# Filler matmuls on the tensor engine in the layer-1 opening and before the expert loop

A Trainium2 kernel in raw Bass, reviewed for correctness before it was run.

## The reference

~~~python
import math
import jax, jax.numpy as jnp
from jax import lax
import numpy as np
D_MODEL = 1024
BATCH = 1
SEQ = 128
DEPTH = 2
DEC_BATCH = 1
DEC_SEQ = 512
PAST_LEN = 128
GRID_W = 64
D_CONV = 512
CONV_WIDTH = 31
N_HEADS = 4
HEAD_DIM = 64
V_DIM = 2 * HEAD_DIM
D_QK = N_HEADS * 2 * HEAD_DIM
D_ATTN = N_HEADS * V_DIM
D_MIX = D_CONV + D_ATTN
D_IN = 2 * D_CONV + 2 * D_QK + D_ATTN
N_EXPERTS = 16
EC_FACTOR = 2
D_EXPERT = 1024
ROPE_BASE = 10000.0
ROPE_AXIS = HEAD_DIM // 2
EPS = 1e-6
Q_BLOCK = 128
kernel_name = "hymba_conformer_diffattn_ec_dit_step"
def rms_norm(x, g):
    x32 = x.astype(jnp.float32)
    y = x32 * lax.rsqrt(jnp.mean(x32 * x32, axis=-1, keepdims=True) + EPS)
    return y.astype(x.dtype) * g
def modulation(cvec, w_mod, b_mod):
    m = jax.nn.silu(cvec) @ w_mod + b_mod
    return jnp.split(m, 6, axis=-1)
def axial_rope_tables(T):
    rows = T // GRID_W
    row = jnp.repeat(jnp.arange(rows, dtype=jnp.float32), GRID_W)
    col = jnp.tile(jnp.arange(GRID_W, dtype=jnp.float32), rows)
    inv = ROPE_BASE ** (-jnp.arange(0, ROPE_AXIS, 2, dtype=jnp.float32) / ROPE_AXIS)
    ar = row[:, None] * inv
    ac = col[:, None] * inv
    shp = (1, T, 1, 1, ROPE_AXIS // 2)
    return (jnp.cos(ar).reshape(shp), jnp.sin(ar).reshape(shp),
            jnp.cos(ac).reshape(shp), jnp.sin(ac).reshape(shp))
def rotate_half_pairs(x, cos, sin):
    n = x.shape[-1] // 2
    x1, x2 = x[..., :n], x[..., n:]
    cos = cos.astype(x.dtype)
    sin = sin.astype(x.dtype)
    return jnp.concatenate([x1 * cos - x2 * sin, x2 * cos + x1 * sin], axis=-1)
def apply_axial_rope(x, rope):
    cos_r, sin_r, cos_c, sin_c = rope
    return jnp.concatenate([rotate_half_pairs(x[..., :ROPE_AXIS], cos_r, sin_r),
                            rotate_half_pairs(x[..., ROPE_AXIS:], cos_c, sin_c)], axis=-1)
def diff_attention(q, k, v, lam):
    B, S = q.shape[0], q.shape[1]
    nb = S // Q_BLOCK
    qb = q.reshape(B, nb, Q_BLOCK, N_HEADS, 2, HEAD_DIM).transpose(1, 0, 2, 3, 4, 5)
    scale = HEAD_DIM ** -0.5
    def one_block(qi):
        s = jnp.einsum('bqhcd,bkhcd->bchqk', qi, k).astype(jnp.float32) * scale
        p = jax.nn.softmax(s, axis=-1)
        a = p[:, 0] - lam * p[:, 1]
        return jnp.einsum('bhqk,bkhv->bqhv', a.astype(v.dtype), v)
    o = lax.map(one_block, qb)
    return o.transpose(1, 0, 2, 3, 4).reshape(B, S, N_HEADS, V_DIM)
def conv_module(a, g, conv_w, conv_b, ln_g, ln_b):
    u = a * jax.nn.sigmoid(g)
    u = lax.conv_general_dilated(
        u, conv_w[:, None, :].astype(u.dtype), window_strides=(1,),
        padding=[(CONV_WIDTH // 2, CONV_WIDTH // 2)],
        dimension_numbers=('NWC', 'WIO', 'NWC'), feature_group_count=D_CONV) + conv_b
    u32 = u.astype(jnp.float32)
    mu = jnp.mean(u32, axis=-1, keepdims=True)
    var = jnp.mean((u32 - mu) ** 2, axis=-1, keepdims=True)
    un = ((u32 - mu) * lax.rsqrt(var + EPS)).astype(u.dtype) * ln_g + ln_b
    return jax.nn.silu(un)
def expert_choice(h, w_router, w_gate, w_up, w_down):
    B, T, D = h.shape
    C = EC_FACTOR * T // N_EXPERTS
    aff = jax.nn.softmax(jnp.einsum('btd,de->bte', h, w_router).astype(jnp.float32), axis=-1)
    gsel, idx = lax.top_k(aff.transpose(0, 2, 1), C)
    xs = jax.vmap(lambda hb, ib: hb[ib])(h, idx)
    hid = jax.nn.silu(jnp.einsum('becd,edf->becf', xs, w_gate)) * jnp.einsum('becd,edf->becf', xs, w_up)
    ye = jnp.einsum('becf,efd->becd', hid, w_down) * gsel[..., None].astype(h.dtype)
    return jax.vmap(lambda yb, ib: jnp.zeros((T, D), yb.dtype).at[ib.reshape(-1)].add(yb.reshape(-1, D)))(ye, idx)
def trunk_layer(x, cvec, layer_idx, rope, ctx_k, ctx_v, norm1_g, w_mod, b_mod, w_in, conv_w, conv_b,
                conv_ln_g, conv_ln_b, lambda_q1, lambda_k1, lambda_q2, lambda_k2, subln_g, w_out,
                norm2_g, w_router, w_gate, w_up, w_down):
    B, T, _ = x.shape
    sh1, sc1, g1, sh2, sc2, g2 = modulation(cvec, w_mod, b_mod)
    h = rms_norm(x, norm1_g) * (1 + sc1) + sh1
    z = h @ w_in
    conv_a, conv_g, q, k, v = jnp.split(
        z, [D_CONV, 2 * D_CONV, 2 * D_CONV + D_QK, 2 * D_CONV + 2 * D_QK], axis=-1)
    q = q.reshape(B, T, N_HEADS, 2, HEAD_DIM)
    k = k.reshape(B, T, N_HEADS, 2, HEAD_DIM)
    v = v.reshape(B, T, N_HEADS, V_DIM)
    if rope is None:
        keys, vals = k, v
    else:
        q = apply_axial_rope(q, rope)
        keys = jnp.concatenate([apply_axial_rope(k, rope), ctx_k.astype(k.dtype)], axis=1)
        vals = jnp.concatenate([v, ctx_v.astype(v.dtype)], axis=1)
    lam_init = 0.8 - 0.6 * math.exp(-0.3 * layer_idx)
    lam = (jnp.exp(jnp.sum(lambda_q1.astype(jnp.float32) * lambda_k1.astype(jnp.float32)))
           - jnp.exp(jnp.sum(lambda_q2.astype(jnp.float32) * lambda_k2.astype(jnp.float32))) + lam_init)
    o = diff_attention(q, keys, vals, lam)
    o = rms_norm(o, subln_g) * (1.0 - lam_init)
    mix = jnp.concatenate([conv_module(conv_a, conv_g, conv_w, conv_b, conv_ln_g, conv_ln_b),
                           o.reshape(B, T, D_ATTN)], axis=-1)
    x = x + g1 * (mix @ w_out)
    h2 = rms_norm(x, norm2_g) * (1 + sc2) + sh2
    x = x + g2 * expert_choice(h2, w_router, w_gate, w_up, w_down)
    return x, k, v
def setup_inputs(seed: int = 0) -> dict:
    key = jax.random.key(seed)
    ks = jax.random.split(key, 32)
    def nrm(k, shape, scale):
        return jax.random.normal(k, shape, jnp.float32) * scale
    gain = lambda k, shape: 1.0 + nrm(k, shape, 0.01)
    return {
        "x_prompt": nrm(ks[0], (BATCH, SEQ, D_MODEL), 1.0),
        "x_sample": nrm(ks[1], (DEC_BATCH, DEC_SEQ, D_MODEL), 1.0),
        "c": nrm(ks[2], (DEC_BATCH, D_MODEL), 1.0),
        "cache_k": nrm(ks[3], (DEC_BATCH, DEPTH, PAST_LEN, N_HEADS, 2, HEAD_DIM), 1.0),
        "cache_v": nrm(ks[4], (DEC_BATCH, DEPTH, PAST_LEN, N_HEADS, V_DIM), 1.0),
        "c_ctx": nrm(ks[5], (D_MODEL,), 1.0),
        "norm1_g": gain(ks[6], (DEPTH, D_MODEL)),
        "w_mod": nrm(ks[7], (DEPTH, D_MODEL, 6 * D_MODEL), 0.5 * D_MODEL ** -0.5),
        "b_mod": nrm(ks[8], (DEPTH, 6 * D_MODEL), 0.02),
        "w_in": nrm(ks[9], (DEPTH, D_MODEL, D_IN), D_MODEL ** -0.5),
        "conv_w": nrm(ks[10], (DEPTH, CONV_WIDTH, D_CONV), CONV_WIDTH ** -0.5),
        "conv_b": nrm(ks[11], (DEPTH, D_CONV), 0.02),
        "conv_ln_g": gain(ks[12], (DEPTH, D_CONV)),
        "conv_ln_b": nrm(ks[13], (DEPTH, D_CONV), 0.02),
        "lambda_q1": nrm(ks[14], (DEPTH, HEAD_DIM), 0.1),
        "lambda_k1": nrm(ks[15], (DEPTH, HEAD_DIM), 0.1),
        "lambda_q2": nrm(ks[16], (DEPTH, HEAD_DIM), 0.1),
        "lambda_k2": nrm(ks[17], (DEPTH, HEAD_DIM), 0.1),
        "subln_g": gain(ks[18], (DEPTH, V_DIM)),
        "w_out": nrm(ks[19], (DEPTH, D_MIX, D_MODEL), D_MIX ** -0.5),
        "norm2_g": gain(ks[20], (DEPTH, D_MODEL)),
        "w_router": nrm(ks[21], (DEPTH, D_MODEL, N_EXPERTS), D_MODEL ** -0.5),
        "w_gate": nrm(ks[22], (DEPTH, N_EXPERTS, D_MODEL, D_EXPERT), D_MODEL ** -0.5),
        "w_up": nrm(ks[23], (DEPTH, N_EXPERTS, D_MODEL, D_EXPERT), D_MODEL ** -0.5),
        "w_down": nrm(ks[24], (DEPTH, N_EXPERTS, D_EXPERT, D_MODEL), D_EXPERT ** -0.5),
        "final_norm_g": gain(ks[25], (D_MODEL,)),
    }
def reference(x_prompt, x_sample, c, cache_k, cache_v, c_ctx, norm1_g, w_mod, b_mod, w_in, conv_w,
              conv_b, conv_ln_g, conv_ln_b, lambda_q1, lambda_k1, lambda_q2, lambda_k2, subln_g,
              w_out, norm2_g, w_router, w_gate, w_up, w_down, final_norm_g):
    rope = axial_rope_tables(x_sample.shape[1])
    c_ctx_vec = c_ctx[None, None, :]
    c_lat = c[:, None, :]
    xp, xs = x_prompt, x_sample
    new_k, new_v = [], []
    for l in range(DEPTH):
        w = (norm1_g[l], w_mod[l], b_mod[l], w_in[l], conv_w[l], conv_b[l], conv_ln_g[l], conv_ln_b[l],
             lambda_q1[l], lambda_k1[l], lambda_q2[l], lambda_k2[l], subln_g[l], w_out[l], norm2_g[l],
             w_router[l], w_gate[l], w_up[l], w_down[l])
        xp, kp, vp = trunk_layer(xp, c_ctx_vec, l, None, None, None, *w)
        new_k.append(kp)
        new_v.append(vp)
        xs, _, _ = trunk_layer(xs, c_lat, l, rope, cache_k[:, l], cache_v[:, l], *w)
    y_prompt = rms_norm(xp, final_norm_g)
    y_sample = rms_norm(xs, final_norm_g)
    new_cache_k = jnp.stack(new_k, axis=1)
    new_cache_v = jnp.stack(new_v, axis=1)
    return (y_prompt, y_sample, new_cache_k, new_cache_v)
_drawn_inputs = setup_inputs
def setup_inputs(seed=0):
    import zlib
    import numpy as np
    out = dict(_drawn_inputs(seed))
    spreads = {}
    factors = {'norm1_g': 5.74,
     'conv_b': 6.766,
     'conv_ln_g': 8.0,
     'conv_ln_b': 8.0,
     'lambda_k2': 2.717,
     'subln_g': 8.0,
     'norm2_g': 6.4,
     'final_norm_g': 5.554}
    for name, (base, spread) in spreads.items():
        noise = np.random.default_rng([zlib.crc32(name.encode()), seed]).standard_normal(out[name].shape)
        drawn = base * np.exp(spread * noise) if base else spread * noise
        out[name] = __import__('jax').numpy.asarray(drawn.astype(out[name].dtype))
    for name, factor in factors.items():
        out[name] = (out[name] * factor).astype(out[name].dtype)
    return out
~~~

## The kernel before

This version passed the check below.

Parts that the change does not touch are left out, as marked.

~~~python
import math
from contextlib import ExitStack
import numpy as np
import concourse.bass as bass
from concourse import mybir
D = 1024
DEPTH = 2
N_CTX, N_LAT, PAST = 128, 512, 128
N_TOK = N_CTX + N_LAT
H, HD = 4, 64
VD = 2 * HD
D_CONV, TAPS = 512, 31
GRID_W = 64
ROPE_BASE, ROPE_AXIS = 10000.0, HD // 2
EXPERTS, D_EXP = 16, 1024
CAP_CTX, CAP_LAT = 2 * N_CTX // EXPERTS, 2 * N_LAT // EXPERTS
CAP = CAP_LAT + CAP_CTX
EPS = 1e-6
P = 128
KD = D // P
TILES = N_TOK // P
CH = D_CONV // P
HALO = TAPS // 2
U_LEN = HALO + N_CTX + HALO + N_LAT + HALO
C_LEN = N_CTX + HALO + N_LAT
LAT0 = N_CTX + HALO
BANK = 512
UNIT = KD * BANK
SLOTS = 6
MAP_STEP = BANK + 3 * P
MOD_ORDER = (0, 1, 2, 3, 4, 5, 10, 11, 6, 7, 8, 9)
MOD_FIRST = 4
BLK = BANK // P
HALF = P // 2
STRIP = P // 4
PROJ_ORDER = (0, 1, 3, 2, 4)
BLOCKS = 4 * BLK + TILES
BLOCK_LIST = tuple(head + tuple((i, b) for i in (2, 3) for b in range(BLK)) for head in (
    ((0, 0), (0, 1), (0, 2), (1, 0), (1, 1), (0, 3), (1, 2), (1, 3)),
    ((0, 0), (1, 0), (0, 1), (1, 1), (0, 2), (0, 3), (1, 2), (1, 3))))
EARLY_BLOCKS = 3
SPLIT = N_TOK // 2
PROJ_SLOTS = ((0, 1), (2, 3))
MOD_SLOTS = ((2, 3), (1, 0))
UNIT_SLOTS = ((2, 3, 4, 5, 1, 0), (1, 0, 4, 5, 3, 2))
OUT_SLOTS = ((1, 0), (3, 2))
MOD_LIST = ([(0, m) for m in (0, 2, 1, 3) + MOD_ORDER[MOD_FIRST:]] + [(1, m) for m in MOD_ORDER[:MOD_FIRST]],
            [(1, m) for m in MOD_ORDER[MOD_FIRST:]])
MOD_EARLY = (MOD_FIRST, MOD_FIRST)
EARLY_SLOTS = ((0, 1, 2, 3), (4, 5, 1, 0))
MOD_BLOCK = 8
MOD_GROUP = 4
MOD_COLS = 2 * MOD_GROUP
ATT = TILES * H
OUT_TILES = (1, 2, 3, 4, 0)
TOP_ROUNDS = CAP // 8
PICK_SPLIT = 32
LAST_SPLIT = 40
PICK_LOAD = 8
RELAYS = 2
RELAY_END = 9
RELAY = KD // 2
PAR_COL = 3 * MOD_COLS * BLK
# ... lines 64 to 69 left out
def build(nc, x_prompt, x_sample, c, cache_k, cache_v, c_ctx, norm1_g, w_mod, b_mod, w_in, conv_w, conv_b,
# ... lines 71 to 74 left out
    ALU, ACT = mybir.AluOpType, mybir.ActivationFunctionType
    AX = mybir.AxisListType.X
    lam_init = [0.8 - 0.6 * math.exp(-0.3 * l) for l in range(DEPTH)]
    ctx = ExitStack()
    with ctx:
        def sb(name, shape, dt=f32):
            return ctx.enter_context(nc.sbuf_tensor(name, shape, dt))
        def signal(name, per_layer=0, unit=1):
            return Signal(ctx.enter_context(nc.semaphore(name)), per_layer, unit)
        def mod_groups(l):
            return len(MOD_LIST[l]) // MOD_GROUP + (1 if l == 0 else 0)
        x_res = nc.dram_tensor("x_res", (N_TOK, D), f32, kind="Internal").ap()
        picks = nc.dram_tensor("picks", (EXPERTS, CAP), u32, kind="Internal").ap()
        pick_gains = nc.dram_tensor("pick_gains", (EXPERTS, CAP), f32, kind="Internal").ap()
# ... lines 89 to 133 left out
        gate2_x = sb("gate2_x", [P, KD, CAP])
        ident = sb("ident", [P, P])
        ones = sb("ones", [P, P])
        conv_cols = sb("conv_cols", [P, DEPTH, TAPS * CH])
        par_cols = sb("par_cols", [P, DEPTH, C_ALL])
# ... lines 139 to 176 left out
        ps = ctx.enter_context(nc.psum_tensor("ps", [P, 8, BANK], f32))
# ... lines 178 to 447 left out
                  .then_inc(gains_loaded.sem, 16)
                def refill_relays(e):
                    for r in range(RELAYS if e < RELAY_END else 0):
                        for j in range(RELAY):
                            if j < RELAY - 1:
                                sp.wait_ge(*relay_copied[r].at(l, (e - 2) * (RELAY - 1) + j + 1))
                            else:
                                sp.wait_ge(*expert_loaded[r].at(l, e))
                            relay_piece(l, e, r, j)
                for e in range(1, EXPERTS):
                    refill_relays(e + 1)
                    for i in range(RELAYS if e < RELAY_END else 0, 6):
                        sp.wait_ge(*expert_used.at(l, e * 6 + (i - 5)))
                        expert_unit(l, e, i)
            for t in range(TILES):
                sp.wait_ge(*y_ready.at(0, t + 1))
                dst = y_prompt[0] if t == 0 else y_sample[0, (t - 1) * P:t * P, :]
                sp.dma_start(dst, mix_flat[:, t * D:(t + 1) * D]).then_inc(y_stored.sem, 16)
            sp.wait_ge(*y_stored.at(0, TILES))
        @block.tensor
        def _(pe):
            pe.wait_ge(*consts_ready.at(0, 2))
            pe.wait_ge(*cond_loaded.at(0, 2))
            nc.tensor.transpose(ps[:, 0, 0:2 * KD], cond_rows, ident[0:2 * KD, 0:2 * KD])\
              .then_inc(setup_transposed.sem, 1)
            pe.wait_ge(*rows_loaded.at(0, 7))
            for l in range(DEPTH):
                o = PAR_COL + l * C_ALL
                last = nc.tensor.transpose(ps[:, 7, o:o + C_ALL], par_rows[:, l, :], ident[0:C_ALL, 0:C_ALL])
            last.then_inc(setup_transposed.sem, 1)
            def conv_transposes():
                pe.wait_ge(*taps_loaded.at(0, 1))
                pe.wait_ge(*mod_rows_copied.at(0, 1))
                for l in range(DEPTH):
                    o = l * TAPS * CH
                    last = nc.tensor.transpose(ps[:, 6, o:o + TAPS * CH], conv_rows[:, l, :],
                                               ident[0:TAPS * CH, 0:TAPS * CH])
                last.then_inc(setup_transposed.sem, 1)
            def past_transposes():
                pe.wait_ge(*misc_loaded.at(0, 4 * DEPTH + 2 * DEPTH))
                for l in range(DEPTH):
                    for h in range(H):
                        last = nc.tensor.transpose(ps[:, 1 + 4 * l, tokens(h)], past_k[:, l, tokens(h)], ident[:])
                last.then_inc(past_transposed.sem, 1)
            pe.wait_ge(*cond_ready.at(0, 1))
            def modulation_rows(l, u):
                pe.wait_ge(mod_loaded[mod_slot(l, u)].sem, 16 * mod_loads(l, u))
                g = u % MOD_GROUP
                if group_starts(l, u) and l + u > 0:
                    pe.wait_ge(*mod_rows_copied.at(l, mod_group(l, u)))
                w = ring[:, mod_slot(l, u), :].rearrange("p (k n) -> p k n", k=KD)
                at = MOD_COLS - 2 - 2 * g
                for k in range(KD):
                    c = k % 4
                    last = nc.tensor.matmul(ps[c * STRIP:(c + 1) * STRIP, 6, :], cond_silu[:, k, at:at + STRIP],
                                            w[:, k, :], start=(k < 4 and group_starts(l, u)),
                                            stop=(k >= 4 and group_ends(l, u)))
                last.then_inc(mod_rows_done.sem, 1)
            def modulation_cols(l, group):
                pe.wait_ge(*mod_rows_copied.at(l, group + 1))
                for b in range(BLK):
                    col = MOD_COLS * (mod_region(l, group) * BLK + b)
                    last = nc.tensor.matmul(ps[:, 7, col:col + MOD_COLS], mod_rows[:, tokens(b)], pair_sum,
                                            start=True, stop=True)
                last.then_inc(mod_cols_done.sem, 1)
            def block_modulation(l, n):
                if l > 0 and n < 2:
                    modulation_rows(l, n + 2)
                if l > 0 and n == EARLY_BLOCKS:
                    modulation_cols(l, 0)
                u = mod_at(l, n - 1)
                if u is not None and group_ends(l, u):
                    modulation_cols(l, mod_group(l, u))
                u = mod_at(l, n)
                if u is not None:
                    modulation_rows(l, u)
            def transpose_back(l, t):
                if t == 0:
                    pe.wait_ge(*added_lo.at(l - 1, EXPERTS))
                    pe.wait_ge(*added_hi.at(l - 1, EXPERTS))
                if t >= 3:
                    pe.wait_ge(*(x_kept if l < DEPTH else y_ready).at(0, t - 2))
                for k in range(KD):
                    last = nc.tensor.transpose(ps[:, 2 * (t % 3) + k // 4, tokens(k % 4)], x2_t[:, k, tokens(t)], ident[:])
                last.then_inc(x_transposed.sem, 1)
            def rstd_row(l, t):
                pe.wait_ge(*rstd_ready.at(l, t + 1))
                if t >= 1:
                    pe.wait_ge(*h_unit_ready.at(l - 1, t))
                nc.tensor.matmul(ps[:, 7, 0:P], rstd[:, t:t + 1].to_broadcast([P, P]), ident[:],
                                 start=True, stop=True).then_inc(rstd_row_ready.sem, 1)
            def transpose_x(l, t):
                pe.wait_ge(*x_norm_ready.at(l, t + 1))
                if t >= 3:
                    pe.wait_ge(*h_lo_ready.at(l, t - 2))
                    pe.wait_ge(*h_hi_ready.at(l, t - 2))
                for k in range(KD):
                    last = nc.tensor.transpose(ps[:, 2 * (t % 3) + k // 4, tokens(k % 4)],
                                               x_all[:, t, tokens(k)], ident[:])
                last.then_inc(x_transposed.sem, 1)
            for l in range(DEPTH):
                def early_block(n, k0, k1):
                    i, b = BLOCK_LIST[l][n]
                    w = ring[:, PROJ_SLOTS[l][i % 2], :].rearrange("p (k n) -> p k n", k=KD)
                    for k in range(k0, k1):
                        for half in range(2):
                            if n == 0 and half == 0:
                                pe.wait_ge(*k_lo_ready.at(0, 2 * k + 2))
                            nc.tensor.matmul(ps[:, 2 * (n % 3) + half, 0:SPLIT], w[:, k, tokens(b)],
                                             mix[:, k, half * SPLIT:(half + 1) * SPLIT], start=(k == 0), stop=False)
                if l == 0:
                    for t in range(2):
                        transpose_x(l, t)
                    modulation_rows(l, 0)
                    for t in range(2, TILES):
                        transpose_x(l, t)
                    modulation_rows(l, 1)
                    pe.wait_ge(*par_ready.at(0, 1))
                    modulation_cols(l, 0)
                    pe.wait_ge(*proj_loaded[0].at(l, 1))
                    pe.wait_ge(*h_lo_ready.at(l, TILES))
                    pe.wait_ge(*h_hi_ready.at(l, TILES))
                    early_block(0, 0, KD // 2)
                    conv_transposes()
                    early_block(1, 0, KD // 2)
                    pe.wait_ge(*taps_ready.at(0, 1))
                    modulation_rows(l, 2)
                    modulation_rows(l, 3)
                    early_block(2, 0, 2)
                    modulation_cols(l, 1)
                    early_block(2, 2, KD // 2)
                else:
                    for u in range(2):
                        modulation_rows(l, u)
                    for t in range(3):
                        transpose_back(l, t)
                    rstd_row(l, 0)
                    for t in range(3, TILES):
                        transpose_back(l, t)
                        rstd_row(l, t - 2)
                    for t in range(TILES - 2, TILES):
                        rstd_row(l, t)
                if l > 0:
                    pe.wait_ge(*h_lo_ready.at(l, SPLIT // P + 1))
                    pe.wait_ge(*h_hi_ready.at(l, SPLIT // P + 1))
                for n, (i, b) in enumerate(BLOCK_LIST[l]):
                    if b == 0:
                        pe.wait_ge(*proj_loaded[i % 2].at(l, i // 2 + 1))
                    w = ring[:, PROJ_SLOTS[l][i % 2], :].rearrange("p (k n) -> p k n", k=KD)
                    if n >= 3:
                        pe.wait_ge(*proj_copied.at(l, n - 2))
                    order = range(KD // 2, KD) if n < EARLY_BLOCKS and l == 0 else range(KD)
                    for half in range(2):
                        if n == 0 and l > 0 and half == 1:
                            pe.wait_ge(*h_lo_ready.at(l, TILES))
                            pe.wait_ge(*h_hi_ready.at(l, TILES))
                        for k in order:
                            if n == 0 and l == 0 and half == 0:
                                pe.wait_ge(*k_hi_ready.at(0, 2 * (k % 4) + 2))
                            last = nc.tensor.matmul(
                                ps[:, 2 * (n % 3) + half, 0:SPLIT], w[:, k, tokens(b)],
                                mix[:, k, half * SPLIT:(half + 1) * SPLIT], start=(k == 0), stop=(k == KD - 1))
                    last.then_inc(proj_done.sem, 1)
                    block_modulation(l, n)
                def conv_means():
                    pe.wait_ge(*chunks_summed.at(l, 1))
                    pe.wait_ge(*proj_copied.at(l, 4 * BLK))
                    if l == 0:
                        pe.wait_ge(*past_copied.at(0, 1))
                    for c0, c1, bank in ((LAT0, C_LEN, 1), (0, N_CTX, 3)):
                        last = nc.tensor.matmul(ps[:, bank, 0:c1 - c0], ones[:], conv_tmp[:, 0, c0:c1],
                                                start=True, stop=True)
                    last.then_inc(mean_ready.sem, 1)
                def conv_squares():
                    pe.wait_ge(*square_added.at(l, CH - 1))
                    for c0, c1, bank in ((LAT0, C_LEN, 5), (0, N_CTX, 3)):
                        last = nc.tensor.matmul(ps[:, bank, 0:c1 - c0], ones[:], conv_tmp[:, 0, c0:c1],
                                                start=True, stop=True)
                    last.then_inc(squares_done.sem, 1)
                if l == 0:
                    pe.wait_ge(*proj_copied.at(l, 4 * BLK))
                    past_transposes()
                pe.wait_ge(*proj_loaded[0].at(l, 3))
                w = ring[:, PROJ_SLOTS[l][0], :].rearrange("p (k n) -> p k n", k=KD)
                for t in range(TILES):
                    n = 4 * BLK + t
                    pe.wait_ge(*proj_copied.at(l, n - 2))
                    for k in range(KD):
                        last = nc.tensor.matmul(ps[:, 2 * (n % 3), :], mix[:, k, tokens(t)], w[:, k, :],
                                                start=(k == 0), stop=(k == KD - 1))
                    last.then_inc(proj_done.sem, 1)
                    block_modulation(l, n)
                    if t == 1:
                        conv_means()
                    if t == 2:
                        conv_squares()
                pe.wait_ge(*mod_rows_copied.at(l, mod_groups(l)))
                for h in range(H):
                    last = nc.tensor.transpose(ps[:, 6, tokens(h)], k_t[:, h, 0:N_CTX], ident[:])
                last.then_inc(keys_transposed.sem, 1)
                pe.wait_ge(*proj_copied.at(l, BLOCKS))
                if l == 0:
                    pe.wait_ge(*setup_copied.at(0, 1))
                def scores(s):
                    t, h = s // H, s % H
                    if s >= 2:
                        pe.wait_ge(*probs_ready.at(l, s - 1))
                    q = [q_t[m * HD:(m + 1) * HD, h, tokens(t)] for m in range(2)]
                    k = [k_t[m * HD:(m + 1) * HD, h, :] for m in range(2)]
                    dst = score_rows(s)
                    if t == 0:
                        for m in range(2):
                            last = nc.tensor.matmul(dst[:, m, :], q[m], k[m][:, 0:N_CTX], start=True, stop=True)
                    else:
                        past = [past_k_t[m * HD:(m + 1) * HD, l, h, :] for m in range(2)]
                        nc.tensor.matmul(dst[:, 1, 0:P], q[1], k[1][:, N_CTX:2 * P], start=True, stop=True)\
                          .then_inc(shared_bank_done.sem, 1)
                        nc.tensor.matmul(dst[:, 0, 0:N_LAT], q[0], k[0][:, N_CTX:N_TOK], start=True, stop=True)
                        nc.tensor.matmul(dst[:, 1, P:N_LAT], q[1], k[1][:, 2 * P:N_TOK], start=True, stop=True)
                        nc.tensor.matmul(dst[:, 1, N_LAT:N_TOK], q[1], past[1], start=True, stop=True)
                        pe.wait_ge(*shared_bank_done.at(l, s - H + 1))
                        last = nc.tensor.matmul(dst[:, 0, N_LAT:N_TOK], q[0], past[0], start=True, stop=True)
                    last.then_inc(scores_done.sem, 1)
                def transposes(s):
                    if s > H and s % H == 3:
                        pe.wait_ge(*o_mixed.at(l, s // H))
                    pe.wait_ge(*a_ready.at(l, s + 1))
                    for j in range(1 if s < H else TILES):
                        if j == 4:
                            pe.wait_ge(*o_copied.at(l, s))
                        dst = ps[:, 6, tokens(j)] if j < 4 else ps[:, 7, 0:P]
                        last = nc.tensor.transpose(dst, a_row[:, s % 2, tokens(j)], ident[:])
                    last.then_inc(a_transposed.sem, 1)
                def values(s):
                    t, h = s // H, s % H
                    pe.wait_ge(*a_col_ready.at(l, s + 1))
                    if s > 0:
                        pe.wait_ge(*o_copied.at(l, s))
                    n = 1 if t == 0 else TILES
                    for j in range(n):
                        if t == 0:
# ... lines 689 to 694 left out
                def o_transposes(t):
# ... lines 696 to 698 left out
                    for h in range(H):
                        last = nc.tensor.transpose(ps[:, 6, tokens(h)], o_tok[:, t % 2, h, :], ident[:])
                    last.then_inc(o_transposed.sem, 1)
                pe.wait_ge(*centred.at(l, CH))
# ... lines 703 to 718 left out
                    if k0 == 0:
                        pe.wait_ge(*o_mixed.at(l, t + 1))
                        if i >= 2:
                            pe.wait_ge(*x2_ready.at(l, i - 1))
                    for at in range(k0, k1):
                        k = order[at]
                        if i == 0 and k == 0:
                            pe.wait_ge(*conv_out_ready.at(l, 1))
                        if i == 0 and k % 4 == 0:
                            pe.wait_ge(*out_loaded[k // 4].at(l, 1))
                        w = ring[:, OUT_SLOTS[l][k // 4], :].rearrange("p (k n) -> p k n", k=KD // 2)
                        for n in range(2):
                            last = nc.tensor.matmul(ps[:, 2 * (i % 2) + n, :], mix[:, k, tokens(t)],
                                                    w[:, k % 4, n * BANK:(n + 1) * BANK],
                                                    start=(at == 0), stop=(at == KD - 1))
                        if i == TILES - 1 and k == 3:
                            last.then_inc(out_lo_used.sem, 1)
                    if k1 == KD:
                        last.then_inc(out_done.sem, 1)
                def x2_transposes(i):
                    pe.wait_ge(*x2_ready.at(l, i + 1))
                    if i > 0:
                        pe.wait_ge(*x2_kept.at(l, i))
                    for k in range(KD):
                        last = nc.tensor.transpose(ps[:, 4 + k // 4, tokens(k % 4)], x_tile[:, i % 2, tokens(k)], ident[:])
                    last.then_inc(x2_transposed.sem, 1)
                def rstd2_row(i):
                    pe.wait_ge(*rstd2_ready.at(l, i + 1))
                    if i >= 2:
                        pe.wait_ge(*h2_unit_ready.at(l, i))
                    nc.tensor.matmul(ps[:, 7, 2 * P:3 * P], rstd[:, TILES:TILES + 1].to_broadcast([P, P]), ident[:],
                                     start=True, stop=True).then_inc(rstd2_row_ready.sem, 1)
                def logit_strips(i):
                    if i == 0:
                        pe.wait_ge(*router_loaded.at(l, 1))
                    pe.wait_ge(*h2_lo_ready.at(l, i + 1))
                    pe.wait_ge(*h2_hi_ready.at(l, i + 1))
                    if i == 1:
                        pe.wait_ge(*r_exp_ready.at(l, i))
                    for k in range(KD):
                        c = k % 4
                        last = nc.tensor.matmul(ps[c * STRIP:(c + 1) * STRIP, strip_bank(i), P:2 * P], router[:, k, :],
                                                mix[:, k, tokens(OUT_TILES[i])], start=(k < 4), stop=(k >= 4))
                    last.then_inc(strips_done.sem, 1)
                def logits(i):
                    pe.wait_ge(*strips_copied.at(l, i + 1))
                    if i > 0:
                        pe.wait_ge(*r_exp_ready.at(l, i))
                    nc.tensor.matmul(ps[:, 6, 0:EXPERTS], logit_rows, strip_sum[:], start=True, stop=True)\
                      .then_inc(logits_done.sem, 1)
                def aff_transpose(i):
                    pe.wait_ge(*aff_ready.at(l, i + 1))
                    if i == 0:
                        pe.wait_ge(*x2_ready.at(l, TILES - 1))
                    else:
                        pe.wait_ge(*aff_copied.at(l, i))
                    nc.tensor.transpose(ps[0:EXPERTS, 2, 0:P], aff[:], ident[:]).then_inc(aff_transposed.sem, 1)
                out_tile(0, 0, 4)
                for v in range(2):
                    for k in range(KD):
                        g = mod[:, l, 2 * KD + k, v:v + 1].to_broadcast([P, P])
                        last = nc.tensor.transpose(ps[:, 2 + 2 * v + k // 4, tokens(k % 4)], g, ident[:])
                last.then_inc(gates_transposed.sem, 1)
                o_transposes(TILES - 1)
                out_tile(0, 4, KD)
                pe.wait_ge(*gates_ready.at(l, 1))
                out_tile(1, 0, KD)
                x2_transposes(0)
                rstd2_row(0)
                out_tile(2, 0, KD)
                logit_strips(0)
                x2_transposes(1)
                logits(0)
                rstd2_row(1)
                out_tile(3, 0, KD)
                logit_strips(1)
                x2_transposes(2)
                logits(1)
                rstd2_row(2)
                out_tile(4, 0, 1)
                aff_transpose(0)
                x2_transposes(3)
                out_tile(4, 1, 2)
                logit_strips(2)
                rstd2_row(3)
                aff_transpose(1)
                out_tile(4, 2, 3)
                logits(2)
                out_tile(4, 3, 4)
                logit_strips(3)
                aff_transpose(2)
                logits(3)
                out_tile(4, 4, 5)
                aff_transpose(3)
                out_tile(4, 5, KD)
                x2_transposes(4)
                rstd2_row(4)
                logit_strips(4)
                logits(4)
                aff_transpose(4)
                def gate_up(e):
                    pe.wait_ge(*picked_lo_ready.at(l, e + 1))
                    pe.wait_ge(*picked_hi_ready.at(l, e + 1))
                    for i in range(4):
                        pe.wait_ge(*expert_loaded[i].at(l, e + 1))
                        w = ring[:, UNIT_SLOTS[l][i], :].rearrange("p (k n) -> p k n", k=KD // 2)
                        for f in range(KD):
                            for kk in range(KD // 2):
                                k = (i // 2) * (KD // 2) + kk
                                for c in range(2):
                                    o = f * P + c * HALF
                                    last = nc.tensor.matmul(
                                        ps[c * HALF:(c + 1) * HALF, 2 * (i % 2) + f // BLK,
                                           f % BLK * CAP:(f % BLK + 1) * CAP],
                                        w[:, kk, o:o + HALF], picked_t[:, k, :],
                                        start=(k == 0 and f % BLK == 0), stop=(k == KD - 1 and f % BLK == BLK - 1))
                        last.then_inc(expert_used.sem, 1)
                def down(e):
                    for half in range(2):
                        pe.wait_ge(*expert_loaded[4 + half].at(l, e + 1))
                        pe.wait_ge(*hid_ready.at(l, 2 * e + half + 1))
                        w = ring[:, UNIT_SLOTS[l][4 + half], :].rearrange("p (k n) -> p k n", k=KD // 2)
                        for d in range(KD):
                            for kk in range(KD // 2):
                                k = half * (KD // 2) + kk
                                for c in range(2):
                                    o = d * P + c * HALF
                                    last = nc.tensor.matmul(
                                        ps[c * HALF:(c + 1) * HALF, 4 + d // BLK, d % BLK * CAP:(d % BLK + 1) * CAP],
                                        w[:, kk, o:o + HALF], hid[:, k, :],
                                        start=(k == 0 and d % BLK == 0), stop=(k == KD - 1 and d % BLK == BLK - 1))
                            if half == 1 and d == BLK - 1:
                                last.then_inc(result_lo_done.sem, 1)
                        last.then_inc(expert_used.sem, 1)
                with nc.Fori(0, EXPERTS, engines=[mybir.EngineType.PE], hint_back_edge=True) as e:
                    gate_up(e)
                    pe.wait_ge(*result_taken.at(l, e + 1))
                    down(e)
            for t in range(TILES):
                transpose_back(DEPTH, t)
        @block.scalar
        def _(act):
            for src, at in ((b_mod, C_BMOD), (norm1_g, C_N1), (norm2_g, C_N2), (conv_b, C_CB),
                            (conv_ln_g, C_LG), (conv_ln_b, C_LB), (subln_g, C_SUB)):
                n = src.shape[1] // P
                act.dma_start(par_rows[at:at + n, :, :], src.rearrange("l (k p) -> k l p", p=P))\
                   .then_inc(rows_loaded.sem, 16)
            act.dma_start(conv_rows, conv_w.rearrange("l t (k p) -> (t k) l p", p=P)).then_inc(taps_loaded.sem, 16)
            act.wait_ge(*consts_ready.at(0, 2))
            act.wait_ge(*setup_transposed.at(0, 1))
            nc.scalar.activation(cond_silu[:, :, MOD_COLS - 2:MOD_COLS].rearrange("p k v -> p v k"),
                                 ps[:, 0, 0:2 * KD].rearrange("p (v k) -> p v k", v=2), ACT.Silu)\
              .then_inc(cond_ready.sem, 1)
            def copy_mod_rows(l, group):
                act.wait_ge(*mod_rows_done.at(l, [u for u in range(len(MOD_LIST[l])) if mod_group(l, u) == group][-1] + 1))
                if l > 0 and group == 0:
                    act.wait_ge(*x_stored.at(0, TILES))
                if l + group > 0:
                    act.wait_ge(*mod_cols_done.at(l, group))
                nc.scalar.activation(mod_rows, ps[:, 6, :], ACT.Copy).then_inc(mod_rows_copied.sem, 1)
            def block_mod_rows(l, n):
                if l > 0 and n == EARLY_BLOCKS - 1:
                    copy_mod_rows(l, 0)
                u = mod_at(l, n)
                if u is not None and group_ends(l, u):
                    copy_mod_rows(l, mod_group(l, u))
            for l in range(DEPTH):
                def square_tile(t):
                    act.wait_ge(*tile_loaded[t].at(l, 1))
                    if t > 0:
                        act.wait_ge(*ssq_ready.at(l, t))
                    nc.scalar.activation(x_tile[:, 1, :], x_all[:, t, :], ACT.Square, accum_out=ssq[:, t:t + 1])\
                      .then_inc(ssq_ready.sem, 1)
                def h_hi(t):
                    act.wait_ge(*h_unit_ready.at(l - 1, t + 1))
                    for k in range(4, KD):
                        last = nc.scalar.activation(mix[:, k, tokens(t)], mix[:, k, tokens(t)],
                                                    ACT.Identity, scale=scale1[:, l, k, vec(t):vec(t) + 1],
                                                    bias=mod[:, l, k, vec(t):vec(t) + 1])
                    last.then_inc(h_hi_ready.sem, 1)
                def square_back(t):
                    act.wait_ge(*x_transposed.at(l, t + 1))
                    if t > 0:
                        act.wait_ge(*ssq_ready.at(l, t))
                    nc.scalar.activation(conv_tmp_flat[:, 0:D],
                                         ps[:, 2 * (t % 3):2 * (t % 3) + 2, :].rearrange("p b n -> p (b n)"), ACT.Square,
                                         accum_out=ssq[:, t:t + 1]).then_inc(ssq_ready.sem, 1)
                if l == 0:
                    for t in range(TILES):
                        square_tile(t)
                    for t in range(TILES):
                        act.wait_ge(*x_transposed.at(l, t + 1))
                        nc.scalar.activation(mix[:, 4:KD, tokens(t)],
                                             ps[:, 2 * (t % 3) + 1, :].rearrange("p (k n) -> p k n", k=4), ACT.Copy)\
                          .then_inc(h_hi_ready.sem, 1)
                    copy_mod_rows(l, 0)
                    copy_mod_rows(l, 1)
                    act.wait_ge(*mod1_ready.at(l, 1))
                    act.wait_ge(*h_hi_ready.at(l, TILES))
                    for k in range(4, KD):
                        for v, cols in ((0, slice(0, N_CTX)), (1, slice(N_CTX, N_TOK))):
# ... lines 920 to 1118 left out
        def _(dve):
# ... lines 1120 to 1126 left out
            def setup_columns():
                dve.wait_ge(*consts_ready.at(0, 2))
                nc.vector.tensor_reduce(strip_sum[:], ident[:].rearrange("p (c n) -> p n c", c=4)[:, 0:EXPERTS, :], AX, ALU.add)
            def setup_par():
                dve.wait_ge(*setup_transposed.at(0, 2))
# ... lines 1132 to 1158 left out
            for l in range(DEPTH):
# ... lines 1160 to 1333 left out
                def row_max(s):
                    dve.wait_ge(*scores_done.at(l, s + 1))
                    nc.vector.tensor_reduce(neg_m[:, s % 2, :], score_rows(s), AX, ALU.max, negate=True)\
                      .then_inc(neg_m_ready.sem, 1)
                def o_norm(t):
# ... lines 1339 to 1405 left out
                def router_max(i):
                    dve.wait_ge(*logits_done.at(l, i + 1))
                    nc.vector.tensor_reduce(r_max[:], ps[:, 6, 0:EXPERTS], AX, ALU.max, negate=True)\
                      .then_inc(r_max_ready.sem, 1)
                def affinity(i):
# ... lines 1411 to 1530 left out
        def _(pool):
# ... lines 1532 to 1541 left out
            nc.gpsimd.memset(neg_half[:], -0.5)
            own(step(nc.gpsimd.memset(ident[:], 0.0)))
            nc.gpsimd.affine_select(out=ident[:], in_=ident[:], compare_op=ALU.not_equal, fill=1.0, base=0,
                                    pattern=[[-1, P]], channel_multiplier=1).then_inc(consts_ready.sem, 1)
            nc.gpsimd.memset(cond_silu[:], 0.0)
            nc.gpsimd.memset(router[:], 0.0)
            nc.gpsimd.memset(ones[:], 1.0).then_inc(consts_ready.sem, 1)
            def load_x(dst, l, t, loaded):
                src = input_rows(t) if l == 0 else x_res[tokens(t), :]
# ... lines 1551 to 1565 left out
            for l in range(DEPTH):
# ... lines 1567 to 1607 left out
                def pick_lo(e):
                    for at in pick_groups(e, True):
                        if e == 0:
                            pool.wait_ge(*top_round.at(l, at // 8 + 1))
# ... lines 1612 to 1641 left out
_INS = ['x_prompt', 'x_sample', 'c', 'cache_k', 'cache_v', 'c_ctx', 'norm1_g', 'w_mod', 'b_mod', 'w_in', 'conv_w',
        'conv_b', 'conv_ln_g', 'conv_ln_b', 'lambda_q1', 'lambda_k1', 'lambda_q2', 'lambda_k2', 'subln_g', 'w_out',
        'norm2_g', 'w_router', 'w_gate', 'w_up', 'w_down', 'final_norm_g']
_OUTS = [((1, N_CTX, D), 'float32'), ((1, N_LAT, D), 'float32'), ((1, DEPTH, N_CTX, H, 2, HD), 'float32'),
# ... lines 1646 to 1654 left out
def kernel(**inputs):
# ... lines 1656 to 1663 left out
    for name, a in given.items():
        arrays[f"in_{name}_dram"] = a
        args.append(nc.dram_tensor(f"in_{name}_dram", a.shape, _mybir.dt.from_np(a.dtype), kind="ExternalInput").ap())
    for i, (shape, dtype) in enumerate(_OUTS):
        dt = _mybir.dt.from_np(_np.dtype(dtype))
        args.append(nc.dram_tensor(f"out_{i}_dram", shape, dt, kind="ExternalOutput").ap())
# ... lines 1670 to 1673 left out
~~~

## The change

The change adds a helper, `keep_clock`, which issues small matmuls of `ident` and `ones` into a PSUM scratch area whose result nobody uses. It runs where the tensor engine would otherwise wait on other engines: between the back-transposes and rstd rows at the start of layer 1, and between the router and the first expert. The aim is to keep the PE array busy enough to stay at its full clock when the dense matmuls begin. The scratch columns are ones that hold no live data at those points.

~~~diff
--- before.py
+++ after.py
@@ -544,8 +544,11 @@
                 for k in range(KD):
                     last = nc.tensor.transpose(ps[:, 2 * (t % 3) + k // 4, tokens(k % 4)],
                                                x_all[:, t, tokens(k)], ident[:])
                 last.then_inc(x_transposed.sem, 1)
+            def keep_clock(n, scratch):
+                for _ in range(n):
+                    nc.tensor.matmul(scratch, ident[:], ones[:], start=True, stop=True)
             for l in range(DEPTH):
                 def early_block(n, k0, k1):
                     i, b = BLOCK_LIST[l][n]
                     w = ring[:, PROJ_SLOTS[l][i % 2], :].rearrange("p (k n) -> p k n", k=KD)
@@ -584,8 +587,9 @@
                     rstd_row(l, 0)
                     for t in range(3, TILES):
                         transpose_back(l, t)
                         rstd_row(l, t - 2)
+                        keep_clock(4, ps[:, 7, 2 * P:3 * P])
                     for t in range(TILES - 2, TILES):
                         rstd_row(l, t)
                 if l > 0:
                     pe.wait_ge(*h_lo_ready.at(l, SPLIT // P + 1))
@@ -815,8 +819,9 @@
                 rstd2_row(4)
                 logit_strips(4)
                 logits(4)
                 aff_transpose(4)
+                keep_clock(8, ps[:, 5, 0:P])
                 def gate_up(e):
                     pe.wait_ge(*picked_lo_ready.at(l, e + 1))
                     pe.wait_ge(*picked_hi_ready.at(l, e + 1))
                     for i in range(4):
~~~

## The check

The check is the build for the chip, then a run in the instruction-level simulator with its race detector on. The run must end, and the outputs must be finite and agree with the reference within bounds. The ways it can end:

A. it passes
B. a data race: two accesses to the same memory (SBUF, PSUM or DRAM) that nothing orders, a PSUM bank conflict among them
C. a semaphore race: a wait that different increments can meet, or an increment or clear that is not ordered with a wait and can change what the wait sees
D. deadlock or hang: instructions wait on each other for ever, whether the build finds the cycle, the simulator stops, or the run times out
E. NaN or inf turns up in an output or on the way
F. wrong values: finite, but they differ from the reference by more than the check allows
G. a read of memory that was never written or still holds another tile's data, or an access out of bounds
H. the build refuses the kernel: no space, an operand or instruction that the hardware rules do not allow, or a check of the builder such as low-precision accumulation
I. the chip stops the program with an error

## The review, before the run

The new matmuls produce nothing that is read, so values matter only if they land on live data. The main risk is ordering on the two PSUM banks.

**Operands and shapes: safe.** `ident[:]` and `ones[:]` are both [128,128] f32. PE waits for `consts_ready` 2 at its start, and the second increment is on the `ones` memset. Output is 128 columns inside one bank, with `start=True, stop=True`.

**Semaphores: safe.** `keep_clock` neither increments nor waits, so every count is unchanged and no new cycle can form.

**Accumulation bits: safe.** `start=True` clears the written-bits of the whole bank in the quadrants that the output touches, here all four. Bank 7 holds only single-shot matmuls and transposes here. The open modulation group is in bank 6. Bank 5 has no open group before `down(0)`.

**Byte overlap in bank 7: safe.** Modulation columns stay within 0:128, and `PAR_COL` is 3·8·4 = 96. The parameter columns are 77 per layer, so they end at 96+154 = 250. `rstd_row` uses 0:128. Columns 256:384 belong to `rstd2_row`, whose layer-0 value was consumed before `added_lo`/`added_hi` reached `EXPERTS`.

**Bank 5 before the experts: probably safe.** Its last writer is `x2_transposes(4)`. `logit_strips(4)` then waits for `h2_lo_ready` and `h2_hi_ready` at 5, and `aff_transpose(4)` waits for `aff_ready`. If h2 is built from the kept copy, the bank's readers are finished. Those readers are in the omitted lines, so some doubt remains. `gate_up` uses banks 0 to 3. `down(0)` is the next writer of bank 5, on the same engine.

**Bank 7 in layer 1: least trusted.** The loop, with real numbers:

- At t=3, `rstd_row(l, 1)` waits for `h_unit_ready.at(l - 1, 1)`, which closes the reader of row 0.
- It then writes `ps[:, 7, 0:P]` and increments `rstd_row_ready`. That releases the engine that reads row 1 from bank 7 to build the h unit. GpSimd cannot read PSUM, so the reader is another engine.
- PE goes straight on to `keep_clock(4, ps[:, 7, 2 * P:3 * P])`, four writes to bank 7 on all 128 partitions. No wait stands between.
- The next wait that covers row 1's reader is `h_unit_ready.at(l - 1, 2)`, inside `rstd_row(l, 2)` in the following trip, after the filler.
- At t=4 the same happens with row 2.

So two groups of four PE writes are unordered against the reads of rows 1 and 2. The bytes differ (0:128 against 256:384), but the bank and every quadrant are the same. The Trainium skill, PSUM page, says a TensorE write together with another engine's read on one bank and quadrant collides even at disjoint columns. It says to guard by bank rather than address.

The overlap is also likely in time: the release of the reader and the filler both follow the same matmul.

The earlier code keeps this discipline. `pe.wait_ge(*par_ready.at(0, 1))` precedes `modulation_cols(l, 0)`, although parameter columns 96:250 and the modulation columns 0:32 that this call writes do not overlap. `logit_strips` also waits for `r_exp_ready` before a write at columns `P:2 * P`, while the logits sit at 0:16. Those waits are hard to explain unless same-bank accesses must be ordered.

A repair would wait for `h_unit_ready` of the row just issued before the filler, or put the scratch in a bank with no concurrent reader. Banks 0 to 5 rotate through `transpose_back`, and bank 6 carries the modulation rows, so each would need its own check.

Chances: A 9%, B 86%, C 1%, D 1%, E 0.5%, F 1%, G 0.5%, H 0.5%, I 0.5%.

Forecast: B.

## The result

The version failed with a data race.

~~~text
PsumBankConflict: PSUM bank conflict (core 0): DVE READ(ps) and the earlier PE WRITE(ps) both use PSUM bank 7, partitions 0-31, and nothing orders them: the earlier instruction is PE instruction #7178 and engine DVE is only synchronized with PE instructions through #7174. Two engines may not access one 2048-byte PSUM bank within the same 32-partition quadrant at the same time, reads included and whether or not their bytes overlap (here partitions 0-127 on PE and 0-127 on DVE): the bank is one single-ported RAM per partition and the hardware does not arbitrate. On trn2 the NEFF runs to completion and NRT reports TRAINIUM_NC_ERROR_TYPE_PSUM_COLLISION (NRT_EXEC_COMPLETED_WITH_ERR, code 1004), a colliding read can return corrupted data and a colliding Activation or DVE write is mostly dropped; measured for every pairing of a PE write, an Activation read or write and a DVE read or write in one block, clean across quadrants and across banks. Order the two with a semaphore wait, or put them on different banks. (neuron-cc's scheduler fences such pairs, in a pass concourse does not run; Tile serializes the accesses to each PSUM bank.)
Prior Instruction I-2460 :  PE Matmult out=[dt.float32@ps_set+3840:[[4096, 128], [1, 128]]] in=[dt.float32@ones_set:[[128, 128], [1, 128]], dt.float32@ident_set:[[128, 128], [1, 128]]] start_tensor_calc=True stop_tensor_calc=True tile_size=(128, 128) tile_position=(0, 0) 
Current Instruction I-25452 : DVE TensorTensor wait:S[rstd_row_ready]>=2 out=[dt.float32@mix_set+128:[[5120, 128], [640, 8], [1, 128]]] in=[dt.float32@qk_set+128:[[5120, 128], [640, 8], [1, 128]], dt.float32@ps_set+3584:[[4096, 128], [0, 8], [1, 128]]] op=AluOpType.mult  update:S[h_unit_ready]++1
~~~

## The repair

A later version passed the same check. Against the failing version:

~~~diff
--- before.py
+++ after.py
@@ -582,19 +582,18 @@
                 else:
                     for u in range(2):
                         modulation_rows(l, u)
                     for t in range(3):
                         transpose_back(l, t)
                     rstd_row(l, 0)
                     for t in range(3, TILES):
                         transpose_back(l, t)
                         rstd_row(l, t - 2)
-                        keep_clock(4, ps[:, 7, 2 * P:3 * P])
                     for t in range(TILES - 2, TILES):
                         rstd_row(l, t)
                 if l > 0:
                     pe.wait_ge(*h_lo_ready.at(l, SPLIT // P + 1))
                     pe.wait_ge(*h_hi_ready.at(l, SPLIT // P + 1))
                 for n, (i, b) in enumerate(BLOCK_LIST[l]):
                     if b == 0:
                         pe.wait_ge(*proj_loaded[i % 2].at(l, i // 2 + 1))
                     w = ring[:, PROJ_SLOTS[l][i % 2], :].rearrange("p (k n) -> p k n", k=KD)
~~~

## Why

**The fault.** In layer 1 the loop body becomes:

- `transpose_back(l, t)`
- `rstd_row(l, t - 2)`
- `keep_clock(4, ps[:, 7, 2 * P:3 * P])`

`rstd_row` writes `ps[:, 7, 0:P]` and increments `rstd_row_ready`. That increment releases the DVE, which reads the row out of bank 7. The PE does not wait for that read. It goes straight on to four more writes into bank 7.

**The order of events.**

1. With `TILES` = 5, the trips are t = 3 and t = 4. Before the loop, `rstd_row(l, 0)` makes the first increment.
2. At t = 3, `rstd_row(l, 1)` waits with `pe.wait_ge(*h_unit_ready.at(l - 1, t))` for one unit. This covers the reader of row 0. It then makes the second increment.
3. The DVE instruction in the message carries `wait:S[rstd_row_ready]>=2`. It writes `mix_set+128`, which is token tile 1, so it belongs to this trip.
4. The fillers follow on the PE. The wait that covers the DVE's row-1 read is in `rstd_row(l, 2)`, one trip later.

The addresses agree. The PE write is at `ps_set+3840`, which is 7·512 + 256: bank 7, columns 256:384. The DVE read is at `ps_set+3584`, which is 7·512: bank 7, columns 0:128. The bytes are disjoint, but the bank and all four quadrants are shared.

The instruction numbers agree too. The DVE is synchronized through PE #7174 and the conflicting write is #7178. The gap of four matches the four fillers if the row matmul is #7174 and each matmul counts as one instruction. That numbering is inferred, not printed.

The same hole stands at t = 4 for row 2. The message reports only one pair, so this comes from the code.

**The repair.** It deletes one line, the `keep_clock` call in this loop, and the version passes. The unordered writes are gone, so the race is cured, not hidden. Between these `rstd_row` calls the PE again writes nothing else to bank 7, and `h_unit_ready` guards the row. The price is that layer 1's opening loses its fillers.

The helper `keep_clock` and the call `keep_clock(8, ps[:, 5, 0:P])` are untouched, and they pass with the rest. So neither the helper nor the idea of a filler matmul was the fault. In the second place the earlier accesses to bank 5 are ordered well enough for the check.

**Keeping the fillers, not run.** A wait `pe.wait_ge(*h_unit_ready.at(l - 1, t - 1))` before the call would order row t − 2's read ahead of the fillers. It would also hold up the PE. If the DVE, in its omitted code, needs a later back-transpose before it makes that unit, this wait could deadlock.

**Not settled.** The message shows that nothing orders the two accesses, not that they overlapped in time. No run shows whether other readers of bank 7 were also exposed, or whether the fillers gained any speed.

## On a chip

It can do harm if the accesses overlap in time. The Trainium skill's PSUM page says a TensorE write and a VectorE read of one bank and quadrant collide even at disjoint columns, with mostly wrong read data and a run that completes with status 1004; here the read is the rstd row that scales tile 1. Whether the two meet in this kernel on a chip was not run.

## The review in hindsight

The review was right, in cause and in letter. The deciding step was to look past byte overlap, which it had already cleared, and ask which engine was still reading the bank: "The next wait that covers row 1's reader is `h_unit_ready.at(l - 1, 2)`, inside `rstd_row(l, 2)` in the following trip, after the filler." The message names exactly this pair, with `rstd_row_ready` at 2.

It also ranked the two call sites correctly. Bank 5 was called "probably safe", and the repaired version passes with that call kept.

One supporting argument is weaker than it reads. It cites the `r_exp_ready` wait in `logit_strips` as a guard on a shared bank. That wait is taken only when `i == 1`, and the bank comes from `strip_bank(i)`, whose definition is omitted. The conclusion does not depend on it.

## What to carry to other kernels

When a kernel gains matmuls whose result nobody reads, treat their output as a real PSUM write and check it by bank and 32-partition quadrant; free columns are not enough. At the point of insertion, take each signal the PE has sent for that bank and find the first PE wait that proves its reader finished. A filler into the same bank and quadrant, placed between a signal and that wait, is a race. An existing wait at the head of the next producer protects only what comes after it.
